# A change to a kernel

A Trainium2 kernel in Tile. Each change is traced through the code before it is run; then its result is given, and at the end why.

## The inputs

From the reference program:

~~~python
D_MODEL = 1024
BATCH = 1
SEQ = 512
DEPTH = 1
GRID_W = 64
CTX_LEN = 256
POOL_GROUPS = 4
POOL_WINDOWS = (2, 4, 8, 16)
POOL_WIDTH = D_MODEL
POOL_GROUP_DIM = POOL_WIDTH // POOL_GROUPS
M_HEADS = 4
M_HEAD_DIM = D_MODEL // M_HEADS
M_WIDTH = M_HEADS * M_HEAD_DIM
CONV_W = 3
CHUNK = 128
D_FF = -(-8 * D_MODEL // (3 * 256)) * 256
N_GATE_COLS = 4 * M_HEADS
IN_COLS = POOL_WIDTH + 4 * M_WIDTH + 2 * D_MODEL + N_GATE_COLS
EPS = 1e-6
kernel_name = "hybrid_pool_mlstm_dit_prefix"
_drawn_inputs = setup_inputs
def setup_inputs(seed: int = 0) -> dict:
    key = jax.random.key(seed)
    ks = jax.random.split(key, 24)
    def nrm(k, shape, scale):
        return jax.random.normal(k, shape, jnp.float32) * scale
    G = POOL_GROUP_DIM
    gi = nrm(ks[11], (DEPTH, 2, M_HEADS), 0.1)
    gf = jnp.linspace(3.0, 6.0, M_HEADS, dtype=jnp.float32) + nrm(ks[12], (DEPTH, 2, M_HEADS), 0.1)
    b_gates = jnp.stack([gi, gf], axis=2).reshape(DEPTH, N_GATE_COLS)
    return {
        "x": nrm(ks[0], (BATCH, SEQ, D_MODEL), 1.0),
        "c": nrm(ks[1], (BATCH, D_MODEL), 1.0),
        "ctx": nrm(ks[2], (BATCH, CTX_LEN, D_MODEL), 1.0),
        "c_ctx": nrm(ks[3], (D_MODEL,), 1.0),
        "norm_mix": 1.0 + nrm(ks[4], (DEPTH, D_MODEL), 0.02),
        "norm_ffn": 1.0 + nrm(ks[5], (DEPTH, D_MODEL), 0.02),
        "norm_final": 1.0 + nrm(ks[6], (D_MODEL,), 0.02),
        "w_ada": nrm(ks[7], (DEPTH, D_MODEL, 6 * D_MODEL), 0.5 * D_MODEL ** -0.5),
        "b_ada": nrm(ks[8], (DEPTH, 6 * D_MODEL), 0.01),
        "w_in": nrm(ks[9], (DEPTH, D_MODEL, IN_COLS), D_MODEL ** -0.5),
        "b_gates": b_gates,
        "conv_w": nrm(ks[13], (DEPTH, CONV_W, 2 * M_WIDTH), CONV_W ** -0.5),
        "conv_b": nrm(ks[14], (DEPTH, 2 * M_WIDTH), 0.01),
        "w_pool": nrm(ks[15], (DEPTH, POOL_GROUPS, G, G), G ** -0.5),
        "pool_scale": 1.0 + nrm(ks[16], (DEPTH, POOL_WIDTH), 0.1),
        "mh_gain": 1.0 + nrm(ks[17], (DEPTH, M_WIDTH), 0.02),
        "w_out": nrm(ks[18], (DEPTH, D_MODEL, D_MODEL), D_MODEL ** -0.5),
        "w_ffn_in": nrm(ks[19], (DEPTH, D_MODEL, 2 * D_FF), D_MODEL ** -0.5),
        "w_ffn_out": nrm(ks[20], (DEPTH, D_FF, D_MODEL), D_FF ** -0.5),
    }
def setup_inputs(seed=0):
    import zlib
    import numpy as np
    out = dict(_drawn_inputs(seed))
    spreads = {}
    factors = {'ctx': 4.666,
     'norm_mix': 8.0,
     'norm_ffn': 8.0,
     'norm_final': 7.788,
     'b_ada': 5.3,
     'conv_w': 12.936,
     'conv_b': 64.0,
     'pool_scale': 3.336,
     'mh_gain': 64.0,
     'c_ctx': 4.465}
    for name, (base, spread) in spreads.items():
        noise = np.random.default_rng([zlib.crc32(name.encode()), seed]).standard_normal(out[name].shape)
        drawn = base * np.exp(spread * noise) if base else spread * noise
        out[name] = __import__('jax').numpy.asarray(drawn.astype(out[name].dtype))
    for name, factor in factors.items():
        out[name] = (out[name] * factor).astype(out[name].dtype)
    return out
~~~

## The kernel

This version passes the check below.

~~~python
import math
from contextlib import ExitStack
import numpy as np
import concourse.bass as bass
import concourse.tile as tile
from concourse import mybir
from concourse._compat import with_exitstack
F32 = mybir.dt.float32
F32R = mybir.dt.float32r
AF = mybir.ActivationFunctionType
ALU = mybir.AluOpType
PSUM = bass.MemoryType.PSUM
DRAM = bass.MemoryType.DRAM
P = 128
D = 1024
KT = D // P
T = 512
TC = 256
NTOK = (T + TC) // P
H = 4
DH = 256
DFF = 2816
FT = DFF // P
EPS = 1e-6
NEG = -1.0e30
NG = 16
BUFS = {"a": 24, "tmp": 7, "kq": 11, "E": 6, "Sp": 10, "m": 7, "pm": 4, "act1": 34, "act2": 10, "x1": 8}
LINE = 256
NEXT = 16
WMAX = KT // 2 * (DH + NG)
PBW = 15 * 71
FIRST = (24, 40, 25, 41, 8, 9)
C_NM, C_NF, C_NFIN = 0, 8, 16
C_CW, C_CB = 24, 72
C_PS, C_MG, C_C, C_CC, C_BA = 88, 96, 104, 112, 120
NPAR = 168
U0, Q0, K0, O0, G5, G6 = 0, 8, 16, 24, 32, 40
WARM = (27, 2, 0, 1, 0)
NOSYNC = mybir.DependencyInfo(mybir.DependencyClass.NoSync, mybir.DependencyReason.DATA)
@with_exitstack
def layer_kernel(ctx: ExitStack, tc, xT, cT, w0, w1, wv0, wv, wada_a, wada_b, par, crow, bg, wpool,
                 wout, wffi, wffo, icnt, consts, out):
    nc = tc.nc
    V = nc.vector
    cnt = [0]
    pools, homes, stacks = {}, {}, {}
    def open_pool(name, tags, side="left"):
        st = ExitStack()
        p = st.enter_context(tc.tile_pool(name=name, bufs=1, side=side, reuse_waits="tile"))
        pools[name] = p
        for t in tags:
            homes[t] = p
        stacks[name] = st
    def close_pool(name):
        stacks.pop(name).close()
    def tl(tag, shape, dtype=F32, bufs=1, align=None):
        cnt[0] += 1
        return homes[tag].tile(shape, dtype, name=f"{tag}_{cnt[0]}", tag=tag, bufs=bufs, align_bytes=align)
    def S(tag, dtype=F32):
        return tl(tag, [P, T], dtype, BUFS[tag], LINE)
    ps = ctx.enter_context(tc.tile_pool(name="ps", bufs=4, space=PSUM))
    dram = ctx.enter_context(tc.tile_pool(name="dram", bufs=1, space=DRAM))
    def PS(tag="ps"):
        cnt[0] += 1
        return ps.tile([P, 512], F32, name=f"{tag}{cnt[0]}", tag=tag, bufs=4)
    open_pool("main", ("wr", "wh", "wl", "a", "tmp", "small", "rc", "rc2"))
    open_pool("mix", ("m", "pm", "pa", "pb"), "right")
    open_pool("kqp", ("kq",))
    open_pool("st", ("x", "cx", "ada", "row"))
    def small(shape, nm, dtype=F32, home="small"):
        return homes[home].tile(shape, dtype, name=nm, tag=nm, bufs=1)
    def tanh_half(out_, in_):
        nc.scalar.activation(out_, in_, AF.Tanh, scale=0.5)
    def gated(out_, t, x):
        V.scalar_tensor_tensor(out_, t, 1.0, x, ALU.add, ALU.mult)
    parm = small([P, NPAR], "parm")
    nc.sync.dma_start(parm, par)
    def pcol(base, j):
        return parm[:, base + j:base + j + 1]
    mhalf = small([P, 8], "mhalf")
    V.memset(mhalf, -0.5)
    sil = small([P, KT, 32], "sil")
    V.memset(sil, 0.0)
    warm = small([P, P], "warm", home="x")
    V.memset(warm, 0.0)
    sg, hc = small([P, 16], "sg"), small([P, 16], "hc")
    V.tensor_scalar(hc, parm[:, C_C:C_C + 16], 0.5, None, ALU.mult)
    tanh_half(sg, parm[:, C_C:C_C + 16])
    for j in range(2):
        gated(sil[:, :, j], sg[:, j * 8:(j + 1) * 8], hc[:, j * 8:(j + 1) * 8])
    bsc1 = small([P, KT], "bsc1")
    V.tensor_scalar(bsc1, parm[:, C_BA + 8:C_BA + 16], 1.0, None, ALU.add)
    bnf1 = small([P, KT], "bnf1")
    V.tensor_scalar(bnf1, parm[:, C_BA + 32:C_BA + 40], 1.0, None, ALU.add)
    half_ps = small([P, KT], "half_ps")
    V.tensor_scalar(half_ps, parm[:, C_PS:C_PS + KT], 0.5, None, ALU.mult)
    quarter_mg = small([P, KT], "quarter_mg")
    V.tensor_scalar(quarter_mg, parm[:, C_MG:C_MG + KT], 0.25, None, ALU.mult)
    x_sb = [tl("x", [P, T], F32, KT) for _ in range(KT)]
    for k in range(KT):
        nc.sync.dma_start(x_sb[k], xT[:, k * T:(k + 1) * T])
    ones = small([P, P], "ones")
    nc.sync.dma_start(ones, consts[:, P:2 * P])
    ident = small([P, P], "ident")
    nc.sync.dma_start(ident, consts[:, :P])
    wbank = PS("pat")
    def keep_warm(n, zero):
        for i in range(n):
            nc.tensor.matmul(wbank[:, :zero.shape[-1]], zero, zero, start=True, stop=True)
    keep_warm(WARM[0], warm)
    def wload(src, n, dst=None, skip=0):
        raw = tl("wr", [P, WMAX], F32, 3)
        nc.sync.dma_start(raw[:, :n], src)
        if dst is None:
            wh, wl = (tl(t, [P, WMAX], F32R, 2, LINE)[:, skip:skip + n] for t in ("wh", "wl"))
            nc.scalar.copy(wh, raw[:, :n])
            V.tensor_sub(wl, raw[:, :n], wh.bitcast(F32))
            return [(wh[:, i * P:(i + 1) * P], wl[:, i * P:(i + 1) * P]) for i in range(n // P)], wh, wl
        parts = []
        for c in range(0, n, T):
            m = min(T, n - c)
            h, l = S(dst, F32R), S(dst, F32R)
            nc.scalar.copy(h[:, :m], raw[:, c:c + m])
            V.tensor_sub(l[:, :m], raw[:, c:c + m], h[:, :m].bitcast(F32))
            parts += [(h[:, i * P:(i + 1) * P], l[:, i * P:(i + 1) * P]) for i in range(m // P)]
        return parts, None, None
    def split(src, h, l):
        nc.scalar.copy(h, src)
        V.tensor_sub(l, src, h.bitcast(F32))
        return h, l
    def tsplit(src, tag):
        return split(src, S(tag, F32R), S(tag, F32R))
    def mm3(dst, wparts, aparts, first=True, last=True):
        n = len(wparts)
        for i, ((wh, wl), (ah, al)) in enumerate(zip(wparts, aparts)):
            nc.tensor.matmul(dst, wh, ah, start=first and i == 0, stop=False)
            nc.tensor.matmul(dst, wh, al, start=False, stop=False)
            nc.tensor.matmul(dst, wl, ah, start=False, stop=last and i == n - 1)
    def vload(src, n, i):
        _, wh, wl = wload(src[:, i * 4 * n:(i + 1) * 4 * n], 4 * n, skip=min(NEXT, WMAX - 4 * n))
        return [(wh[:, c * n:(c + 1) * n], wl[:, c * n:(c + 1) * n]) for c in range(4)]
    class SumSq:
        def __init__(self, urgent=()):
            self.q = S("tmp")
            self.urgent = urgent
            self.n = {}
            self.last = {}
        def add(self, src, c):
            n = self.n[c.start] = self.n.get(c.start, 0) + 1
            if n == 1:
                nc.scalar.activation(self.q[:, c], src, AF.Square)
                return
            sq = S("tmp")
            nc.scalar.activation(sq[:, c], src, AF.Square)
            if n == KT and c.start in self.urgent:
                self.last[c.start] = sq
            else:
                V.tensor_add(self.q[:, c], self.q[:, c], sq[:, c])
        def rstd_cols(self, c):
            n = (c.stop - c.start) // P
            bank = PS("pat" if self.free else "ps")
            for i in range(n):
                o = slice(c.start + i * P, c.start + (i + 1) * P)
                terms = [self.q] + [q for s, q in self.last.items() if s == c.start]
                for t, q in enumerate(terms):
                    nc.tensor.matmul(bank[:, 2 * i:2 * i + 2], q[:, o], ones[:, 0:2], start=t == 0, stop=t == len(terms) - 1)
            sd = tl("rc", [P, 4], F32, 2)
            V.tensor_scalar(sd[:, :n], bank[:, :2 * n].rearrange("p (i w) -> p i w", w=2)[:, :, 0], 1.0 / D, EPS,
                            ALU.mult, ALU.add)
            nc.gpsimd.tensor_tensor(sd[:, :n], sd[:, :n], mhalf[:, :n], ALU.pow)
            return sd
        def rstd_rows(self, sd, c):
            n = (c.stop - c.start) // P
            bank = PS("pat" if self.free else "ps")
            for i in range(n):
                nc.tensor.matmul(bank[:, i * P:(i + 1) * P], sd[:, i:i + 1].broadcast_to([P, P]), ident, start=True, stop=True)
            return bank[:, :n * P]
        free = False
    ALL = slice(0, T)
    HALF = (slice(0, T // 2), slice(T // 2, T))
    manual = tc.manual_schedule(engines={mybir.EngineType.PE, mybir.EngineType.Activation, mybir.EngineType.DVE})
    manual.__enter__()
    stx = SumSq((0,))
    for k in range(KT):
        stx.add(x_sb[k], ALL)
    rs_x = S("m")
    mods = small([P, 48], "mods")
    sm = small([P, KT, 2], "sm")
    shm = small([P, KT, 2], "shm")
    def mod_rows(k):
        raw = tl("ada", [P, KT, 256], F32, 3)
        nc.sync.dma_start(raw.rearrange("p k c -> p (k c)"), wada_a[k])
        acc = PS()
        for r in range(2):
            for g in range(4):
                nc.tensor.matmul(acc[32 * g:32 * g + 32, :256], sil[:, 4 * r + g, :], raw[:, 4 * r + g, :],
                                 start=r == 0, stop=r == 1, tile_position=(0, 32 * g))
        rows = S("tmp")
        nc.scalar.copy(rows[:, :256], acc[:, :256])
        return rows
    def mod_cols(k, rows):
        bank = PS()
        for w in range(2):
            nc.tensor.transpose(bank[:, w * P:(w + 1) * P], rows[:, w * P:(w + 1) * P], ident)
        both = tl("rc2", [P, 2, 2], F32, 2)
        V.tensor_reduce(both, bank[:, :2 * P].rearrange("p (w g j) -> p w j g", w=2, g=4)[:, :, 0:2, :],
                        mybir.AxisListType.X, ALU.add)
        V.tensor_scalar(shm[:, k, :], both[:, 0, :], pcol(C_BA, k), None, ALU.add)
        V.tensor_scalar(sm[:, k, :], both[:, 1, :], bsc1[:, k:k + 1], pcol(C_NM, k), ALU.add, ALU.mult)
    def modulate(src, r, scale, shift, h, l, between=None):
        t1 = S("tmp")
        t1 = t1[:, :src.shape[-1]]
        V.scalar_tensor_tensor(t1, src, scale, r, ALU.mult, ALU.mult)
        nc.scalar.activation(h, t1, AF.Identity, bias=shift)
        if between:
            between()
        V.scalar_tensor_tensor(l, t1, shift, h.bitcast(F32), ALU.add, ALU.subtract)
        return h, l
    aT, acT = [], []
    acc0 = [PS("ps" if i < 2 else "pat") for i in range(len(FIRST) - 1)] + [wbank]
    cxt = [tl("cx", [P, T], F32, 4) for _ in range(4)]
    c_sb = [cxt[k // 2][:, (k % 2) * TC:(k % 2 + 1) * TC] for k in range(KT)]
    stc = SumSq()
    rs_c = S("m")
    def ctx_quad(k):
        t, h, l = [], [], []
        for e in range(4):
            if e % 2 == 0:
                tt, hh, ll = S("tmp"), S("a", F32R), S("a", F32R)
            o = e % 2 * TC
            t.append(tt[:, o:o + TC])
            acT.append((hh[:, o:o + TC], ll[:, o:o + TC]))
        for e in range(4):
            V.scalar_tensor_tensor(t[e], c_sb[k + e], sm[:, k + e, 1:2], rs_c[:, :TC], ALU.mult, ALU.mult)
        for e in range(4):
            nc.scalar.activation(acT[k + e][0], t[e], AF.Identity, bias=shm[:, k + e, 1:2])
        for e in range(4):
            V.scalar_tensor_tensor(acT[k + e][1], t[e], shm[:, k + e, 1:2], acT[k + e][0].bitcast(F32),
                                   ALU.add, ALU.subtract)
    w_first = []
    def stage(k, r):
        n = len(FIRST) * P
        raw, wh, wl = tl("wr", [P, WMAX], F32, 3), tl("wh", [P, WMAX], F32R, 2, LINE), tl("wl", [P, WMAX], F32R, 2, LINE)
        nc.sync.dma_start(raw[:, :n], w0[k])
        nc.scalar.copy(wh[:, :n], raw[:, :n])
        aT.append(modulate(x_sb[k], r, sm[:, k, 0:1], shm[:, k, 0:1], S("a", F32R), S("a", F32R),
                           lambda: V.tensor_sub(wl[:, :n], raw[:, :n], wh[:, :n].bitcast(F32))))
        w_first.append([(wh[:, i * P:(i + 1) * P], wl[:, i * P:(i + 1) * P]) for i in range(len(FIRST))])
    def products(k, lo, hi, parts=((0, 0), (0, 1), (1, 0))):
        for i in range(lo, hi):
            for w, x in parts:
                nc.tensor.matmul(acc0[i], w_first[k][i][w], aT[k][x], start=k + w + x == 0, stop=k == KT - 1 and w == 1)
    nf = len(FIRST)
    sd = stx.rstd_cols(ALL)
    keep_warm(WARM[1], warm)
    rows = mod_rows(0)
    keep_warm(WARM[2], warm)
    r = stx.rstd_rows(sd, ALL)
    mod_cols(0, rows)
    stage(0, r)
    keep_warm(WARM[3], warm)
    rows = mod_rows(1)
    keep_warm(WARM[4], warm)
    products(0, 0, nf, ((0, 0),))
    mod_cols(1, rows)
    nc.scalar.copy(rs_x, r)
    stage(1, rs_x)
    for k in range(KT):
        parts = ((0, 0), (0, 1), (1, 0))[0 if k else 1:]
        products(k, 0, nf // 2, parts)
        if k + 2 < KT:
            rows = mod_rows(k + 2)
        products(k, nf // 2, nf, parts)
        if k + 2 < KT:
            mod_cols(k + 2, rows)
            stage(k + 2, rs_x)
        if k < 4:
            nc.sync.dma_start(cxt[k], cT[:, k * 512:(k + 1) * 512])
            for e in range(2):
                stc.add(c_sb[2 * k + e], slice(0, TC))
        if k == 4:
            sd = stc.rstd_cols(slice(0, TC))
        if k == 5:
            nc.scalar.copy(rs_c[:, :TC], stc.rstd_rows(sd, slice(0, TC)))
        if k == KT - 2:
            wv_first = vload(wv0, DH + NG, 0)
        if k in (5, 6):
            ctx_quad(4 * (k - 5))
    manual.__exit__(None, None, None)
    wv_first += vload(wv0, DH + NG, 1)
    acc0 = dict(zip(FIRST, acc0))
    def conv_part(acc, n, j, dsts=None):
        y = S("tmp")
        nc.scalar.activation(y[:, :n], acc[:, :n], AF.Identity, bias=pcol(C_CB, j), scale=pcol(C_CW, 16 + j))
        V.scalar_tensor_tensor(y[:, 1:n], acc[:, 0:n - 1], pcol(C_CW, j), y[:, 1:n], ALU.mult, ALU.add)
        V.scalar_tensor_tensor(y[:, 0:n - 1], acc[:, 1:n], pcol(C_CW, 32 + j), y[:, 0:n - 1], ALU.mult, ALU.add)
        s = S("tmp")
        tanh_half(s[:, :n], y[:, :n])
        gated(y[:, :n], s[:, :n], y[:, :n])
        return split(y[:, :n], *dsts) if dsts else tsplit(y, "kq")
    def lat_tile(idx):
        if idx in acc0:
            return acc0[idx]
        acc = PS()
        mm3(acc, wload(w1[idx], D)[0], aT)
        return acc
    def crow_setup():
        t = tl("pb", [P, PBW], F32, 2)
        nc.sync.dma_start(crow_s, crow.broadcast_to([P, D]))
        tanh_half(t[:, :D], crow_s)
        gated(crow_s, t[:, :D], crow_s)
    def queries(h):
        return [conv_part(lat_tile(Q0 + 2 * h + dk), T, 2 * h + dk) for dk in range(2)]
    def keys(h):
        ks = []
        kch, kcl = S("kq", F32R), S("kq", F32R)
        for dk in range(2):
            w = wload(w1[K0 + 2 * h + dk], D, None if h else "Sp")[0]
            acc, acc2 = PS(), PS()
            mm3(acc[:, :TC], w, acT)
            mm3(acc2, w, aT)
            o = dk * TC
            ch, cl = conv_part(acc, TC, KT + 2 * h + dk, (kch[:, o:o + TC], kcl[:, o:o + TC]))
            lh, ll = conv_part(acc2, T, KT + 2 * h + dk)
            ks.append([(a[:, i * P:(i + 1) * P], b[:, i * P:(i + 1) * P])
                       for a, b, m in ((ch, cl, 2), (lh, ll, 4)) for i in range(m)])
        return ks
    def pooled(j):
        w = (2, 4, 8, 16)[j // 2]
        acc = lat_tile(U0 + j)
        R, W0 = 8, 64
        lw, rw = w // 2, w // 2 - 1
        wid = W0 + lw + rw
        rl, rr = (lw, rw) if w <= 8 else (0, 0)
        def view(t, r, c):
            return t[:, :r * c].rearrange("p (r c) -> p r c", r=r)
        def pb(r, c):
            return view(tl("pb", [P, PBW], F32, 2), r, c)
        u3 = acc.rearrange("p (r c) -> p r c", r=R)
        n = R + rl + rr
        A = view(tl("pa", [P, PBW]), n, wid)
        nc.gpsimd.memset(A, 0.0)
        nc.scalar.copy(A[:, rl:rl + R, lw:lw + W0], u3)
        steps = [1] + [2 ** (i + 1) for i in range({2: 0, 4: 1, 8: 2, 16: 3}[w])]
        cur = A
        if w <= 8:
            for st in steps:
                B = pb(n - st, wid)
                V.tensor_add(B, cur[:, 0:n - st, :], cur[:, st:n, :])
                cur, n = B, n - st
        else:
            while n > 1:
                B = pb(n // 2, wid)
                V.tensor_add(B, cur[:, 0:n // 2, :], cur[:, n // 2:n, :])
                cur, n = B, n // 2
        cw = wid
        for st in steps:
            B = pb(n, cw - st)
            V.tensor_add(B, cur[:, :, 0:cw - st], cur[:, :, st:cw])
            cur, cw = B, cw - st
        ic = S("tmp")
        nc.sync.dma_start(ic, icnt[j // 2:j // 2 + 1, :].broadcast_to([P, T]))
        mean = S("tmp")
        m3 = mean.rearrange("p (r c) -> p r c", r=R)
        i3 = ic.rearrange("p (r c) -> p r c", r=R)
        V.tensor_mul(m3, cur if n == R else cur.broadcast_to([P, R, W0]), i3)
        V.tensor_sub(m3, m3, A[:, rl:rl + R, lw:lw + W0])
        return tsplit(mean, "pm")
    def pool_mix(g, pp):
        parts, _, _ = wload(wpool[g], 2 * DH)
        ys = []
        for e in range(2):
            acc = PS()
            mm3(acc, [parts[2 * i + e] for i in range(2)], pp)
            y1 = S("tmp")
            nc.scalar.activation(y1, acc, AF.Copy, scale=half_ps[:, 2 * g + e:2 * g + e + 1])
            ys.append(y1)
        return ys
    def tanh_tile(idx, tag):
        s = S(tag)
        tanh_half(s, lat_tile(idx))
        return s
    def mgate(j):
        s = tanh_tile(O0 + j, "m")
        V.tensor_scalar(s, s, 1.0, None, ALU.add)
        mgs[j] = s
        yield
        gated(s, tanh_tile(G6 + j, "tmp"), s)
        yield
    mgs = [None] * KT
    def mgate_all(j):
        for _ in mgate(j):
            pass
    def late_mod(lo, hi):
        for i in range(lo, hi):
            wa = tl("pb", [P, PBW], F32, 2)
            nc.sync.dma_start(wa[:, :D], wada_b[i])
            V.scalar_tensor_tensor(wa[:, :D], wa[:, :D], 0.5, crow_s, ALU.mult, ALU.mult,
                                   accum_out=mods[:, i:i + 1])
    crow_s = small([P, D], "crow_s", home="pa")
    close_pool("st")
    open_pool("att", ("vh", "vl", "Sp", "E", "gate"))
    maskF, maskB = (small([P, P], n, home="gate") for n in ("maskF", "maskB"))
    for i, t in ((2, maskF), (3, maskB)):
        nc.sync.dma_start(t, consts[:, i * P:(i + 1) * P])
    cst = S("tmp")
    nc.sync.dma_start(cst, consts[:, 4 * P:8 * P])
    triU, triL, sel127, sel0 = (cst[:, i * P:(i + 1) * P] for i in range(4))
    def atok(i):
        src = acT if i < 2 else aT
        i -= 0 if i < 2 else 2
        return [(h[:, i * P:(i + 1) * P], l[:, i * P:(i + 1) * P]) for h, l in src]
    bgt = small([P, NG], "bgt", home="gate")
    nc.sync.dma_start(bgt, bg.broadcast_to([P, NG]))
    gif = small([P, 2, 2, 6, H], "gif", home="gate")
    def values(h, wp=None):
        n = DH + NG if h == 0 else DH
        if wp is None:
            wp = vload(wv[h - 1], n, 0) + vload(wv[h - 1], n, 1)
        vh = tl("vh", [P, NTOK, DH + 2], F32R)
        vl = tl("vl", [P, NTOK, DH + 2], F32R)
        nc.gpsimd.memset(vh[:, :, DH:DH + 1].bitcast(F32), 1.0)
        nc.gpsimd.memset(vh[:, :, DH + 1:DH + 2].bitcast(F32), 0.0)
        nc.gpsimd.memset(vl[:, :, DH:DH + 2].bitcast(F32), 0.0)
        accs = {}
        for i, half in ((2, 0), (3, 0), (4, 0), (2, 1), (3, 1), (4, 1), (5, 0), (5, 1), (0, 0), (0, 1), (1, 0), (1, 1)):
            if half == 0:
                accs[i] = PS()
            acc = accs[i]
            for kk in range(4 * half, 4 * half + 4):
                (wh, wl), (ah, al) = wp[kk], atok(i)[kk]
                nc.tensor.matmul(acc[:, :n], ah, wh, start=kk == 0, stop=False)
                nc.tensor.matmul(acc[:, :n], ah, wl, start=False, stop=False)
                nc.tensor.matmul(acc[:, :n], al, wh, start=False, stop=kk == KT - 1)
            if half == 0:
                continue
            if h == 0:
                gsrc = acc[:, DH:DH + NG].rearrange("p (d c h) -> p d c h", d=2, c=2)
                bsrc = bgt.rearrange("p (d c h) -> p d c h", d=2, c=2)
                for d, j in ((0, i), (1, 1 - i if i < 2 else 7 - i)):
                    V.tensor_add(gif[:, :, d, j, :], gsrc[:, d], bsrc[:, d])
            nc.scalar.copy(vh[:, i, :DH], acc[:, :DH])
            V.tensor_sub(vl[:, i, :DH], acc[:, :DH], vh[:, i, :DH].bitcast(F32))
        return vh, vl
    NGC = 2 * 6 * H
    def gates():
        def E(nm, shape=(P, 2, 6, H)):
            return small(list(shape), nm, home="gate")
        def flat(t):
            return t.rearrange("p d j h -> p (d j h)")
        gi, gf = flat(gif[:, 0]), flat(gif[:, 1])
        ab, u, w, w2, pl, lf = (E(n, (P, NGC)) for n in ("g_ab", "g_u", "g_w", "g_w2", "g_pl", "g_lf"))
        V.scalar_tensor_tensor(ab, gf, -1.0, gf, ALU.mult, ALU.max)
        nc.scalar.activation(u, ab, AF.Exp, scale=-1.0)
        V.tensor_scalar(w, u, 2.0, None, ALU.add)
        V.reciprocal(w, w)
        V.tensor_mul(w, w, u)
        V.tensor_mul(w2, w, w)
        V.tensor_scalar(pl, w2, 1.0 / 15.0, None, ALU.mult)
        for c in (13.0, 11.0, 9.0, 7.0, 5.0, 3.0):
            V.scalar_tensor_tensor(pl, pl, 1.0 / c, w2, ALU.add, ALU.mult)
        V.scalar_tensor_tensor(pl, pl, 1.0, w, ALU.add, ALU.mult)
        V.tensor_scalar(lf, gf, 0.0, None, ALU.min)
        V.scalar_tensor_tensor(lf, pl, -2.0, lf, ALU.mult, ALU.add)
        yield
        hn = NGC // 2
        acc = PS("pat")
        nc.tensor.matmul(acc[:, 0:hn], triU, lf[:, 0:hn], start=True, stop=True)
        nc.tensor.matmul(acc[:, hn:NGC], triL, lf[:, hn:NGC], start=True, stop=True)
        b = E("g_b")
        V.tensor_copy(flat(b), acc[:, :NGC])
        acc = PS("pat")
        nc.tensor.matmul(acc[:, :NGC], ones, lf, start=True, stop=True)
        bL = E("g_bL")
        V.tensor_copy(flat(bL), acc[:, :NGC])
        g = E("g_g")
        V.tensor_sub(flat(g), gi, flat(b))
        Ml = E("g_Ml")
        rowmax = S("tmp")
        for d in range(2):
            acc = PS("pat")
            nc.tensor.transpose(acc[:hn, :P], g[:, d].rearrange("p j h -> p (j h)"), ident)
            row = rowmax[:hn, 2 * d * P:(2 * d + 1) * P]
            V.tensor_copy(row, acc[:hn, :P])
            mr = rowmax[:hn, (2 * d + 1) * P:(2 * d + 2) * P]
            a_, b_ = (row, mr) if d == 0 else (row[:, ::-1], mr[:, ::-1])
            V.tensor_tensor_scan(b_, a_, a_, NEG, ALU.max, ALU.max)
            acc = PS("pat")
            nc.tensor.transpose(acc[:, :hn], mr, ident[:hn, :hn])
            V.tensor_copy(Ml[:, d].rearrange("p j h -> p (j h)"), acc[:, :hn])
        acc = PS("pat")
        for d, sel in ((0, sel127), (1, sel0)):
            nc.tensor.matmul(acc[:, d * hn:(d + 1) * hn], sel, Ml[:, d].rearrange("p j h -> p (j h)"),
                             start=True, stop=True)
        MLb = E("g_MLb")
        V.tensor_copy(flat(MLb), acc[:, :NGC])
        m0 = E("g_m0")
        V.memset(m0[:, :, 0, :], 0.0)
        for j in range(5):
            V.tensor_max(m0[:, :, j + 1, :], m0[:, :, j, :], MLb[:, :, j, :])
            V.tensor_add(m0[:, :, j + 1, :], m0[:, :, j + 1, :], bL[:, :, j, :])
        Mr = E("g_Mr")
        V.tensor_max(flat(Mr), flat(m0), flat(Ml))
        nM = E("g_nM", (P, 2, H, 4))
        V.tensor_scalar(nM[:, 0].rearrange("p h j -> p j h"), Mr[:, 0, 2:6, :], -1.0, None, ALU.mult)
        V.tensor_scalar(nM[:, 1].rearrange("p h j -> p j h"), Mr[:, 1, 5:1:-1, :], -1.0, None, ALU.mult)
        acc = PS("pat")
        nc.tensor.transpose(acc[:32, :P], nM.rearrange("p d h j -> p (d h j)"), ident)
        rows = E("g_rows", (32, P))
        V.tensor_copy(rows, acc[:32, :P])
        rd = dram.tile([32, P], F32, name="rd")
        nc.sync.dma_start(rd, rows)
        gx, c1, em = E("g_gx"), E("g_c1"), E("g_em")
        V.tensor_add(flat(gx), flat(g), flat(bL))
        V.tensor_add(flat(c1), flat(m0), flat(bL))
        V.tensor_add(flat(em), flat(b), flat(Mr))
        nc.scalar.activation(flat(em), flat(em), AF.Exp, scale=-1.0)
        G = E("g_G")
        ws = E("g_ws", (P, 2, 2, 4, H))
        for j in range(1, 5):
            V.tensor_copy(G[:, :, j - 1, :], g[:, :, j - 1, :])
            for d in range(2):
                V.tensor_add(G[:, d, 0:j, :], G[:, d, 0:j, :], bL[:, d, j - 1:j, :].broadcast_to([P, j, H]))
            if j in (2, 4):
                wj = ws[:, (j - 2) // 2]
                for d in range(2):
                    V.tensor_sub(wj[:, d, 0:j, :], G[:, d, 0:j, :], m0[:, d, j:j + 1, :].broadcast_to([P, j, H]))
                    nc.scalar.activation(wj[:, d, 0:j, :], wj[:, d, 0:j, :], AF.Exp)
                    V.tensor_scalar(wj[:, d, 0:j, :], wj[:, d, 0:j, :], 1.0 / 64.0, None, ALU.mult)
        yield dict(g=g, gx=gx, m0=m0, c1=c1, em=em, ws=ws, rd=rd)
    def decays(h, gt, th):
        sa, msk = S("E"), S("tmp")
        nc.sync.dma_start(sa.rearrange("p (d j t) -> p d j t", d=2, j=2),
                          gt["rd"].rearrange("(o d h j) t -> h o d j t", o=1, d=2, h=H)
                          [h][:, :, 2 * th:2 * th + 2, :].broadcast_to([P, 2, 2, P]))
        for d, m in ((0, maskF), (1, maskB)):
            nc.gpsimd.tensor_add(msk[:, d * 256:(d + 1) * 256].rearrange("p (j t) -> p j t", j=2),
                                 sa[:, d * 256:(d + 1) * 256].rearrange("p (j t) -> p j t", j=2),
                                 m.rearrange("p (o t) -> p o t", o=1).broadcast_to([P, 2, P]))
        Es = []
        for d in range(2):
            j0 = 2 + 2 * th if d == 0 else 4 - 2 * th
            def col(nm, j):
                return gt[nm][:, d, j, h:h + 1]
            near, far = (0, 1) if d == 0 else (1, 0)
            blk = lambda t, e: t[:, d * 256 + e * P:d * 256 + (e + 1) * P]
            E = S("E")
            o = {(0, 0): 0, (0, 1): P, (1, 1): 2 * P} if d == 0 else {(0, 0): 0, (1, 0): P, (1, 1): 2 * P}
            for (s_, t_), c in o.items():
                row, bias = ((blk(sa, t_), col("gx", j0)) if s_ != t_ else
                             (blk(msk, t_), col("g", j0 if s_ == near else j0 + 1)))
                nc.scalar.activation(E[:, c:c + P], row, AF.Exp, bias=bias)
            nc.scalar.activation(blk(sa, near), blk(sa, near), AF.Exp, bias=col("m0", j0))
            nc.scalar.activation(blk(sa, far), blk(sa, far), AF.Exp, bias=col("c1", j0))
            Es.append(E)
        return sa, Es
    mT = [None] * KT
    def attention(h, qs, ks, vals, gt, fill):
        vh, vl = vals
        ss, rst = (tl(n, [P, 4], F32, 2) for n in ("ss", "rst"))
        mt = [S("m") for _ in range(2)]
        for e in range(2):
            mT[2 * h + e] = mt[e]
        def scores(th, dec):
            sa, Es = dec
            own = 1 + th
            parts = [[{} for _ in range(NTOK)] for _ in range(2)]
            for pr in (0, 1, 2):
                acc = PS("pat")
                for e in range(2):
                    for dk in range(2):
                        qh, ql = (z[:, th * 256:(th + 1) * 256] for z in qs[dk])
                        kh, kl = ks[dk][2 * pr + e]
                        o = acc[:, e * 256:(e + 1) * 256]
                        nc.tensor.matmul(o, kh, qh, start=dk == 0, stop=False)
                        nc.tensor.matmul(o, kh, ql, start=False, stop=False)
                        nc.tensor.matmul(o, kl, qh, start=False, stop=dk == 1)
                for d in range(2):
                    j0 = 2 + 2 * th if d == 0 else 4 - 2 * th
                    if pr == own:
                        St, n = Es[d], 3 * P
                        cut = ((0, 2 * P, 0), (2 * P, P, 3 * P)) if d == 0 else ((0, P, 0), (P, 2 * P, 2 * P))
                        for c, m, a0 in cut:
                            V.scalar_tensor_tensor(St[:, c:c + m], acc[:, a0:a0 + m], 1.0 / 64.0, St[:, c:c + m],
                                                   ALU.mult, ALU.mult)
                        where = ((0, 0, 0), (0, 1, P), (1, 1, 2 * P)) if d == 0 else ((0, 0, 0), (1, 0, P), (1, 1, 2 * P))
                    elif pr == 0 or (pr < own if d == 0 else pr > own):
                        St, n = S("tmp"), 4 * P
                        for e in range(2):
                            src = 2 * pr + e
                            jp = src if d == 0 else (1 - src if src < 2 else 7 - src)
                            V.scalar_tensor_tensor(St[:, e * 256:(e + 1) * 256], acc[:, e * 256:(e + 1) * 256],
                                                   gt["ws"][:, (j0 - 2) // 2, d, jp, h:h + 1],
                                                   sa[:, d * 256:(d + 1) * 256], ALU.mult, ALU.mult)
                        where = tuple((e, t, e * 256 + t * P) for e in range(2) for t in range(2))
                    else:
                        continue
                    Sh, Sl = S("Sp", F32R), S("Sp", F32R)
                    split(St[:, :n], Sh[:, :n], Sl[:, :n])
                    for e, t, c in where:
                        parts[d][2 * pr + e][t] = (Sh[:, c:c + P], Sl[:, c:c + P])
            return parts
        def apply(th, parts):
            hs = []
            for t in range(2):
                i = 2 * th + t
                av, rec = [], []
                for d in range(2):
                    acc = PS("pat")
                    srcs = [s for s in range(NTOK) if t in parts[d][s]]
                    for n, s in enumerate(srcs):
                        sh_, sl_ = parts[d][s][t]
                        o = acc[:, :DH + 2]
                        nc.tensor.matmul(o, sh_, vh[:, s, :], start=n == 0, stop=False)
                        nc.tensor.matmul(o, sh_, vl[:, s, :], start=False, stop=False)
                        nc.tensor.matmul(o, sl_, vh[:, s, :], start=False, stop=n == len(srcs) - 1)
                    r = tl("rec", [P, 1], F32, 6)
                    j = 2 + i if d == 0 else 5 - i
                    V.tensor_max(r, acc[:, DH:DH + 1], gt["em"][:, d, j, h:h + 1])
                    V.scalar_tensor_tensor(r, acc[:, DH:DH + 1], -1.0, r, ALU.mult, ALU.max)
                    V.reciprocal(r, r)
                    av.append(acc)
                    rec.append(r)
                hb = S("tmp")
                nc.scalar.activation(hb[:, :DH], av[1][:, :DH], AF.Copy, scale=rec[1])
                hh = hb[:, DH:2 * DH]
                V.scalar_tensor_tensor(hh, av[0][:, :DH], rec[0], hb[:, :DH], ALU.mult, ALU.add)
                nc.scalar.activation(hb[:, :DH], hh, AF.Square, accum_out=ss[:, i:i + 1])
                hs.append(hh)
            c2 = slice(2 * th, 2 * th + 2)
            V.tensor_scalar(ss[:, c2], ss[:, c2], 1.0 / DH, EPS, ALU.mult, ALU.add)
            nc.gpsimd.tensor_tensor(rst[:, c2], ss[:, c2], mhalf[:, :2], ALU.pow)
            for t in range(2):
                V.tensor_scalar(hs[t], hs[t], rst[:, 2 * th + t:2 * th + t + 1], None, ALU.mult)
            return th, hs
        def turn(th, hs):
            tp = PS("pat")
            for t in range(2):
                for e in range(2):
                    nc.tensor.transpose(tp[:, e * 256 + t * P:e * 256 + (t + 1) * P], hs[t][:, e * P:(e + 1) * P], ident)
            for e in range(2):
                nc.scalar.activation(mt[e][:, th * 256:(th + 1) * 256], tp[:, e * 256:(e + 1) * 256], AF.Copy,
                                     scale=quarter_mg[:, 2 * h + e:2 * h + e + 1])
        p0 = scores(0, decays(h, gt, 0))
        dec = decays(h, gt, 1)
        next(fill)
        a0 = apply(0, p0)
        p1 = scores(1, dec)
        next(fill)
        turn(*a0)
        a1 = apply(1, p1)
        return lambda: turn(*a1)
    for t in ("ss", "rst", "rec"):
        homes[t] = homes["pa"]
    yd = dram.tile([6, P, T], F32, name="yd")
    ylast = []
    def finish(j, y1, mg):
        V.tensor_mul(mg, mg, mT[j])
        V.tensor_add(y1, y1, mg)
        if j < 6:
            nc.sync.dma_start(yd[j], y1)
        else:
            ylast.append(y1)
    ys = [None] * KT
    def y_split(j):
        y = S("tmp")
        nc.sync.dma_start(y, yd[j])
        ys[j] = tsplit(y, "act1")
    crow_setup()
    for h in range(H):
        tg = None
        if h == 0:
            mgate_all(0)
            mgate_all(1)
            q_ = queries(0)
        v = values(h, None if h else wv_first)
        if h == 0:
            gen = gates()
            next(gen)
            k_ = keys(0)
            gt = next(gen)
            tg = [tanh_tile(G5 + e, "m") for e in range(2)]
        rest = attention(h, q_, k_, v, gt, mgate((2, 3, 4, 6)[h]))
        if h == H - 1:
            close_pool("att")
            close_pool("kqp")
            open_pool("late1", ("act1",))
            for j in range(6):
                y_split(j)
        pp = [pooled(2 * h + e) for e in range(2)]
        if h == 0:
            q1 = queries(1)
        rest()
        if h > 1:
            mgate_all(2 * h + 1)
        if tg is None and h < H - 1:
            tg = [tanh_tile(G5 + 2 * h + e, "tmp") for e in range(2)]
        yb = pool_mix(h, pp)
        if h == H - 1:
            tg = [tanh_tile(G5 + 2 * h + e, "tmp") for e in range(2)]
        for e in range(2):
            gated(yb[e], tg[e], yb[e])
            finish(2 * h + e, yb[e], mgs[2 * h + e])
        if h < H - 1:
            q_, k_ = queries(h + 1) if h else q1, keys(h + 1)
        late_mod(16 + 11 * (h - 1), min(48, 16 + 11 * h)) if h else None
    lb = small([P, 32], "lb")
    V.tensor_add(lb, mods[:, 16:48], parm[:, C_BA + 16:C_BA + 48])
    g1, sh2, g2 = lb[:, 0:8], lb[:, 8:16], lb[:, 24:32]
    V.tensor_scalar(g2, g2, 0.5, None, ALU.mult)
    sc2 = small([P, 8], "sc2")
    V.tensor_add(sc2, mods[:, 32:40], bnf1)
    V.tensor_mul(sc2, sc2, parm[:, C_NF:C_NF + 8])
    for j in (6, 7):
        ys[j] = tsplit(ylast[j - 6], "act1")
    close_pool("mix")
    open_pool("late2", ("x1", "act2"), "right")
    def half(parts, c):
        return [(h[:, c], l[:, c]) for h, l in parts]
    st1 = SumSq((T // 2,))
    SumSq.free = True
    x1 = []
    for j in range(KT):
        xr = S("x1")
        nc.sync.dma_start(xr, xT[:, j * T:(j + 1) * T])
        x1.append(xr)
    def proj_out(j, w, c, acc=None):
        if acc is None:
            acc = PS()
            mm3(acc[:, c], w, half(ys, c))
        V.scalar_tensor_tensor(x1[j][:, c], acc[:, c], g1[:, j:j + 1], x1[j][:, c], ALU.mult, ALU.add)
        for c_ in ((c,) if c != ALL else HALF):
            st1.add(x1[j][:, c_], c_)
    NW = 4
    accs = []
    for j in range(2):
        accs.append((PS(), wload(wout[j], D)[0]))
        mm3(accs[j][0], accs[j][1][:6], ys[:6], last=False)
    for j, (acc, w) in enumerate(accs):
        mm3(acc, w[6:], ys[6:], first=False)
        proj_out(j, None, ALL, acc)
    for j in range(2, NW):
        proj_out(j, wload(wout[j], D)[0], ALL)
    wo = {j: wload(wout[j], D, "act1")[0] for j in range(NW, KT)}
    hp = [(S("a", F32R), S("a", F32R)) for _ in range(KT)]
    def ffn_norm(sd, c):
        r = st1.rstd_rows(sd, c)
        for k in range(KT):
            modulate(x1[k][:, c], r, sc2[:, k:k + 1], sh2[:, k:k + 1], hp[k][0][:, c], hp[k][1][:, c])
    act = []
    def ffn_pair(j, c, wg, wu, dst, between=None):
        accg, accu = PS(), PS()
        mm3(accg[:, c], wg, half(hp, c))
        s = S("tmp")
        tanh_half(s[:, c], accg[:, c])
        gated(s[:, c], s[:, c], accg[:, c])
        r = between() if between else None
        mm3(accu[:, c], wu, half(hp, c))
        V.tensor_mul(s[:, c], s[:, c], accu[:, c])
        split(s[:, c], dst[0][:, c], dst[1][:, c])
        return r
    def act_tiles(j):
        t = "act2" if j >= 17 else "act1"
        act.append((S(t, F32R), S(t, F32R)))
        return act[j]
    for j in range(NW, KT):
        proj_out(j, wo[j], HALF[0])
    proj_out(NW, wo[NW], HALF[1])
    sd = st1.rstd_cols(HALF[0])
    proj_out(NW + 1, wo[NW + 1], HALF[1])
    ffn_norm(sd, HALF[0])
    for j in range(NW + 2, KT):
        proj_out(j, wo[j], HALF[1])
    first = []
    for j in range(2):
        d = "act1" if j else None
        first.append((wload(wffi[2 * j], D, d)[0], wload(wffi[2 * j + 1], D, d)[0], act_tiles(j)))
    sd = ffn_pair(0, HALF[0], *first[0], lambda: st1.rstd_cols(HALF[1]))
    ffn_norm(sd, HALF[1])
    ffn_pair(1, HALF[0], *first[1])
    for j in range(2):
        ffn_pair(j, HALF[1], *first[j])
    for j in range(2, FT):
        wg, wu = wload(wffi[2 * j], D)[0], wload(wffi[2 * j + 1], D)[0]
        ffn_pair(j, ALL, wg, wu, act_tiles(j))
    st2 = SumSq((T // 2,))
    def ffn_out(j, c, w, after_first=None):
        acc = PS()
        for c0, wp in w():
            if c0 and after_first:
                after_first = after_first()
            mm3(acc[:, c], wp, half(act[c0:c0 + len(wp)], c), first=c0 == 0, last=c0 + len(wp) == FT)
        V.scalar_tensor_tensor(x1[j][:, c], acc[:, c], g2[:, j:j + 1], x1[j][:, c], ALU.mult, ALU.add)
        for c_ in ((c,) if c != ALL else HALF):
            st2.add(x1[j][:, c_], c_)
    def wchunks(j, dst=None):
        for c0 in range(0, FT, KT):
            n = min(KT, FT - c0)
            yield c0, wload(wffo[j][:, c0 * P:(c0 + n) * P], n * P, dst)[0]
    for j in range(6):
        ffn_out(j, ALL, lambda: wchunks(j))
    wl_ = {j: list(wchunks(j, "a")) for j in (6, 7)}
    def final(i, sd):
        c = HALF[i]
        r = st2.rstd_rows(sd, c)
        for j in range(0, KT, 2):
            if j % 4 == 0:
                raw = tl("wr", [P, WMAX], F32, 3)[:, :2 * T].rearrange("p (j t) -> p j t", j=4)
            for e in range(2):
                V.scalar_tensor_tensor(raw[:, j % 4 + e, :], x1[j + e][:, c], pcol(C_NFIN, j + e), r, ALU.mult, ALU.mult)
            nc.sync.dma_start(out.rearrange("p (j t) -> p j t", j=KT)[:, j:j + 2, c], raw[:, j % 4:j % 4 + 2, :])
    for j in (6, 7):
        ffn_out(j, HALF[0], lambda: wl_[j])
    ffn_out(6, HALF[1], lambda: wl_[6])
    sd = st2.rstd_cols(HALF[0])
    ffn_out(7, HALF[1], lambda: wl_[7], lambda: final(0, sd))
    final(1, st2.rstd_cols(HALF[1]))
    for n in ("late2", "late1", "main"):
        close_pool(n)
def _cols(w, n=P):
    K, N = w.shape
    return np.ascontiguousarray(w.reshape(K // P, P, N // n, n).transpose(2, 1, 0, 3)).reshape(N // n, P, K // P * n)
def _col(v):
    return v.reshape(-1, P).T
def _consts():
    i = np.arange(P)
    s, t = i[:, None], i[None, :]
    z = np.zeros((P, P), np.float32)
    sel127, sel0 = z.copy(), z.copy()
    sel127[127] = 1
    sel0[0] = 1
    return np.concatenate([np.eye(P), z + 1, np.where(s <= t, 0, NEG), np.where(s >= t, 0, NEG),
                           s <= t, s >= t, sel127, sel0], 1).astype(np.float32)
def _icnt():
    out = []
    for w in (2, 4, 8, 16):
        def cnt(n):
            t = np.arange(n)
            return np.clip(t + w // 2, 0, n) - np.clip(t - w // 2, 0, n)
        out.append((1.0 / (cnt(8)[:, None] * cnt(64)[None, :])).reshape(-1))
    return np.stack(out).astype(np.float32)
def kernel(**inputs):
    import concourse.bacc as _bacc
    import concourse.tile as _tile
    from concourse.bass_utils import run_bass_kernel_spmd as _run
    a = {k: np.asarray(v) for k, v in inputs.items()}
    w_in = a["w_in"][0]
    wa = a["w_ada"][0]
    vcols = w_in[:, 3 * D:4 * D]
    gates = w_in[:, 7 * D:]
    def vblock(w):
        return np.ascontiguousarray(w.reshape(KT, P, -1).transpose(1, 0, 2)).reshape(P, -1)
    main = np.concatenate([w_in[:, 0:3 * D], w_in[:, 4 * D:7 * D]], 1)
    early = wa[:, :2 * D].reshape(KT, P, 2, KT, P).transpose(3, 1, 0, 2, 4).reshape(KT, P, KT * 2 * P)
    w1 = _cols(main)
    w0 = w1[list(FIRST)].reshape(len(FIRST), P, KT, P).transpose(2, 1, 0, 3).reshape(KT, P, -1)
    par = np.concatenate([_col(a["norm_mix"][0]), _col(a["norm_ffn"][0]), _col(a["norm_final"]),
                          _col(a["conv_w"][0][0]), _col(a["conv_w"][0][1]), _col(a["conv_w"][0][2]),
                          _col(a["conv_b"][0]), _col(a["pool_scale"][0]), _col(a["mh_gain"][0]),
                          _col(a["c"][0]), _col(a["c_ctx"]), _col(a["b_ada"][0])], 1)
    ffi = _cols(a["w_ffn_in"][0]).reshape(2, FT, P, D).transpose(1, 0, 2, 3).reshape(2 * FT, P, D)
    arrays = {
        "xT": a["x"][0].T.reshape(KT, P, T).transpose(1, 0, 2).reshape(P, -1),
        "cT": a["ctx"][0].T.reshape(KT, P, TC).transpose(1, 0, 2).reshape(P, -1),
        "w0": w0,
        "w1": w1,
        "wv0": vblock(np.concatenate([vcols[:, :DH], gates], 1)),
        "wv": np.stack([vblock(vcols[:, h * DH:(h + 1) * DH]) for h in range(1, H)]),
        "wada_a": early,
        "wada_b": wa.T.reshape(48, P, D),
        "par": par,
        "crow": a["c"].reshape(1, D),
        "bg": a["b_gates"].reshape(1, NG),
        "wpool": a["w_pool"][0].reshape(4, 2, P, DH).transpose(0, 2, 1, 3).reshape(4, P, 2 * DH),
        "wout": _cols(a["w_out"][0]),
        "wffi": ffi,
        "wffo": _cols(a["w_ffn_out"][0]),
        "icnt": _icnt(),
        "consts": _consts(),
    }
    arrays = {f"in_{k}": np.ascontiguousarray(v) for k, v in arrays.items()}
    nc = _bacc.Bacc("TRN2", target_bir_lowering=False, num_devices=1)
    args = [nc.dram_tensor(k, v.shape, mybir.dt.from_np(v.dtype), kind="ExternalInput").ap() for k, v in arrays.items()]
    args.append(nc.dram_tensor("out_0", (P, KT * T), F32, kind="ExternalOutput").ap())
    with _tile.TileContext(nc) as tc:
        layer_kernel(tc, *args)
    r = _run(nc, [arrays], core_ids=[0])
    o = np.asarray(r.results[0]["out_0"])
    return np.ascontiguousarray(o.reshape(P, KT, T).transpose(2, 1, 0)).reshape(1, T, D)
~~~

## The check

Each version is built for the chip and then run in the instruction-level simulator with its race detector on. The run must end, and the outputs must be finite and agree with the reference within bounds. A version can fail by a data race, a semaphore race, a deadlock, NaN or inf, wrong values, a read of memory that it has not written, or a refusal by the build. The simulator fills memory that was never written with NaN and refuses most reads of bytes that still belong to an earlier tile. Tile gives a tile its slot at its first write; tiles of one tag take their slots in the order in which the code first writes them, while other ready work may be reordered; a deadlock over slots is found when the kernel is built. The race detector takes semaphore waits and drains, with what follows from them, as order. Queue order serves between TensorE's matmuls and transposes, except in the row-tile case below; on another engine it does not order a compute instruction's write after an earlier compute instruction's read, whatever the distance. It also counts as data races, when nothing orders them, two engines on one PSUM bank and 32-partition quadrant, reads included; two matmuls from different row tiles of one tiling mode into one bank and quadrant; and two Pool instructions in which different Q7 cores both read or both write the same 16 partitions, the cores being counted from each operand's start partition. A wait on an engine's compute instruction covers its earlier compute instructions. Most reads of SBUF or PSUM bytes last written under another tensor's name are refused, padding included.

## Change 1, to the kernel above

~~~diff
--- before.py
+++ after.py
@@ -26,7 +26,7 @@
 NG = 16
 BUFS = {"a": 24, "tmp": 7, "kq": 11, "E": 6, "Sp": 10, "m": 7, "pm": 4, "act1": 34, "act2": 10, "x1": 8}
 LINE = 256
-NEXT = 16
+NEXT = 48
 WMAX = KT // 2 * (DH + NG)
 PBW = 15 * 71
 FIRST = (24, 40, 25, 41, 8, 9)
@@ -99,7 +99,9 @@
     x_sb = [tl("x", [P, T], F32, KT) for _ in range(KT)]
     for k in range(KT):
         nc.sync.dma_start(x_sb[k], xT[:, k * T:(k + 1) * T])
-    ones = small([P, P], "ones")
+    ones, mean_d = small([P, P], "ones"), small([P, 2], "mean_d")
+    V.memset(mean_d, 1.0 / D)
+    ones_d = mean_d[:, 0:1].broadcast_to([P, P])
     nc.sync.dma_start(ones, consts[:, P:2 * P])
     ident = small([P, P], "ident")
     nc.sync.dma_start(ident, consts[:, :P])
@@ -156,25 +158,15 @@
                 self.last[c.start] = sq
             else:
                 V.tensor_add(self.q[:, c], self.q[:, c], sq[:, c])
-        def rstd_cols(self, c):
-            n = (c.stop - c.start) // P
-            bank = PS("pat" if self.free else "ps")
-            for i in range(n):
-                o = slice(c.start + i * P, c.start + (i + 1) * P)
-                terms = [self.q] + [q for s, q in self.last.items() if s == c.start]
-                for t, q in enumerate(terms):
-                    nc.tensor.matmul(bank[:, 2 * i:2 * i + 2], q[:, o], ones[:, 0:2], start=t == 0, stop=t == len(terms) - 1)
-            sd = tl("rc", [P, 4], F32, 2)
-            V.tensor_scalar(sd[:, :n], bank[:, :2 * n].rearrange("p (i w) -> p i w", w=2)[:, :, 0], 1.0 / D, EPS,
-                            ALU.mult, ALU.add)
-            nc.gpsimd.tensor_tensor(sd[:, :n], sd[:, :n], mhalf[:, :n], ALU.pow)
-            return sd
-        def rstd_rows(self, sd, c):
-            n = (c.stop - c.start) // P
-            bank = PS("pat" if self.free else "ps")
-            for i in range(n):
-                nc.tensor.matmul(bank[:, i * P:(i + 1) * P], sd[:, i:i + 1].broadcast_to([P, P]), ident, start=True, stop=True)
-            return bank[:, :n * P]
+        def mean(self, c):
+            bank = PS("pat" if self.free else "ps")[:, :c.stop - c.start]
+            terms = [self.q] + [q for s, q in self.last.items() if s == c.start]
+            for t, q in enumerate(terms):
+                nc.tensor.matmul(bank, ones_d, q[:, c], start=t == 0, stop=t == len(terms) - 1)
+            return bank
+        def rstd(self, bank, dst):
+            V.tensor_scalar(dst, bank, EPS, -0.5, ALU.add, ALU.mult)
+            return dst
         free = False
     ALL = slice(0, T)
     HALF = (slice(0, T // 2), slice(T // 2, T))
@@ -251,19 +243,18 @@
             for w, x in parts:
                 nc.tensor.matmul(acc0[i], w_first[k][i][w], aT[k][x], start=k + w + x == 0, stop=k == KT - 1 and w == 1)
     nf = len(FIRST)
-    sd = stx.rstd_cols(ALL)
+    sd = stx.mean(ALL)
     keep_warm(WARM[1], warm)
     rows = mod_rows(0)
     keep_warm(WARM[2], warm)
-    r = stx.rstd_rows(sd, ALL)
+    stx.rstd(sd, rs_x)
     mod_cols(0, rows)
-    stage(0, r)
+    stage(0, rs_x)
     keep_warm(WARM[3], warm)
     rows = mod_rows(1)
     keep_warm(WARM[4], warm)
     products(0, 0, nf, ((0, 0),))
     mod_cols(1, rows)
-    nc.scalar.copy(rs_x, r)
     stage(1, rs_x)
     for k in range(KT):
         parts = ((0, 0), (0, 1), (1, 0))[0 if k else 1:]
@@ -279,9 +270,9 @@
             for e in range(2):
                 stc.add(c_sb[2 * k + e], slice(0, TC))
         if k == 4:
-            sd = stc.rstd_cols(slice(0, TC))
+            sd = stc.mean(slice(0, TC))
         if k == 5:
-            nc.scalar.copy(rs_c[:, :TC], stc.rstd_rows(sd, slice(0, TC)))
+            stc.rstd(sd, rs_c[:, :TC])
         if k == KT - 2:
             wv_first = vload(wv0, DH + NG, 0)
         if k in (5, 6):
@@ -744,7 +735,7 @@
     wo = {j: wload(wout[j], D, "act1")[0] for j in range(NW, KT)}
     hp = [(S("a", F32R), S("a", F32R)) for _ in range(KT)]
     def ffn_norm(sd, c):
-        r = st1.rstd_rows(sd, c)
+        r = st1.rstd(sd, S("tmp")[:, c])
         for k in range(KT):
             modulate(x1[k][:, c], r, sc2[:, k:k + 1], sh2[:, k:k + 1], hp[k][0][:, c], hp[k][1][:, c])
     act = []
@@ -766,7 +757,7 @@
     for j in range(NW, KT):
         proj_out(j, wo[j], HALF[0])
     proj_out(NW, wo[NW], HALF[1])
-    sd = st1.rstd_cols(HALF[0])
+    sd = st1.mean(HALF[0])
     proj_out(NW + 1, wo[NW + 1], HALF[1])
     ffn_norm(sd, HALF[0])
     for j in range(NW + 2, KT):
@@ -775,7 +766,7 @@
     for j in range(2):
         d = "act1" if j else None
         first.append((wload(wffi[2 * j], D, d)[0], wload(wffi[2 * j + 1], D, d)[0], act_tiles(j)))
-    sd = ffn_pair(0, HALF[0], *first[0], lambda: st1.rstd_cols(HALF[1]))
+    sd = ffn_pair(0, HALF[0], *first[0], lambda: st1.mean(HALF[1]))
     ffn_norm(sd, HALF[1])
     ffn_pair(1, HALF[0], *first[1])
     for j in range(2):
@@ -802,7 +793,7 @@
     wl_ = {j: list(wchunks(j, "a")) for j in (6, 7)}
     def final(i, sd):
         c = HALF[i]
-        r = st2.rstd_rows(sd, c)
+        r = st2.rstd(sd, S("tmp")[:, c])
         for j in range(0, KT, 2):
             if j % 4 == 0:
                 raw = tl("wr", [P, WMAX], F32, 3)[:, :2 * T].rearrange("p (j t) -> p j t", j=4)
@@ -812,9 +803,9 @@
     for j in (6, 7):
         ffn_out(j, HALF[0], lambda: wl_[j])
     ffn_out(6, HALF[1], lambda: wl_[6])
-    sd = st2.rstd_cols(HALF[0])
+    sd = st2.mean(HALF[0])
     ffn_out(7, HALF[1], lambda: wl_[7], lambda: final(0, sd))
-    final(1, st2.rstd_cols(HALF[1]))
+    final(1, st2.mean(HALF[1]))
     for n in ("late2", "late1", "main"):
         close_pool(n)
 def _cols(w, n=P):
~~~

### Trace

**Step 1. The hunks in order.**
- `NEXT` goes from 16 to 48. It feeds `skip` in `vload`, so it moves columns inside the `wh`/`wl` tiles.
- A new tile `mean_d` [128, 2] enters pool `main`, is memset to 1/D, and gives `ones_d`, a [128, 128] step-0 view.
- `rstd_cols` and `rstd_rows` become `mean` (matmul of `ones_d` with `q` into one PSUM bank) and `rstd` (one Vector instruction from PSUM to SBUF). Tag `rc` loses its use.
- The first block now writes `rs_x` directly, and the Scalar copy into it goes.
- The ctx block writes `rs_c[:, :TC]` from Vector, and its Scalar copy goes.
- `ffn_norm` and `final` put the statistic in an `S("tmp")` slice. The callers use `mean`.

**Step 2. Does `skip` stay inside the tile?** `WMAX` = 4·272 = 1088. For n = 272, 4n = 1088 and skip = min(48, 0) = 0. For n = 256, 4n = 1024 and skip = min(48, 64) = 48, so columns 48..1071 are used. Scalar writes `wh` and Vector writes `wl` over exactly that slice, and `vload` returns subslices of it. Columns 0..47 are never read. The slice closes with `[:, skip:skip + n]`.

**Step 3. Is `mean_d` written before use?** `V.memset(mean_d, 1.0 / D)` covers both columns, under that name, before any `mean`. The view reads column 0 only. It is 8 bytes per partition before padding, and the two `rc` buffers of 16 bytes go away, so space is not in question. `ones` is still loaded by DMA and used in `gates`.

**Step 4. Is the matmul legal and right?** `nc.tensor.matmul(bank, ones_d, q[:, c], ...)` takes a stationary of 128 × 128 F32 with K = 128, a moving operand of 128 × 512 F32 for `ALL` and 128 × 256 for a half. The Trainium skill's PSUM page limits a matmul output to one bank, 512 fp32 columns; 512 fits exactly. The stationary's later dimension steps 0 elements along a partition, and dim 0 steps one row, which fits the rule that partitions come from dim 0. Output row m, column n is the sum over k of q[k, n]/1024, the same on all 128 rows.

The terms need counting. `stx` has urgent start 0: the eighth square is kept in `last[0]` and is the second term. `stc` has none, so one term with start and stop both true. `st1` and `st2` have urgent start 256: `HALF[0]` has one term, `HALF[1]` two. Each of the terms is summed over 128 partitions, and together they hold eight squares per partition, so the bank holds the mean over 1024 features. Correct so far.

**Step 5. Do PSUM slots still turn over?** In the manual block the `ps` tag has four slots. `acc0[0]` and `acc0[1]` hold two. The ctx bank is written at k = 4 and is now held until `stc.rstd` at k = 5, so one slot remains for `mod_rows(7)` and then `mod_cols(7)`. The `mod_rows` accumulator is read by `nc.scalar.copy(rows[:, :256], ...)`, and the transposes need `rows` anyway, so the slot frees before the next write must go. `V.tensor_reduce` frees the `mod_cols` bank. There is no cycle. Early on, stx needs one `ps` bank where two were used, and it is freed by Vector before `mod_cols(0, rows)`.

**Step 6. Do `tmp` and `m` slots turn over, and are the reads ordered?** `rs_x` is first written by Vector and still before `rs_c`. `stage(0, rs_x)` reads it on Vector and Tile supplies the wait. In `ffn_norm` one `tmp` of seven is held over eight `modulate` calls, each taking one more `tmp` released in turn; st1's `q` and its `last` tile, with one `ffn_pair` scratch, stay under seven. In `final` the held `tmp` is read by `scalar_tensor_tensor` only, and `final` adds no other `tmp`. During `final(0, ...)`, st2's `q`, the held slice and a square for column half 1 fit. In `stage(0, r)` and `ffn_norm`, `modulate` previously had `r` in PSUM and now has two SBUF inputs, both starting at partition 0, so they share a quadrant.

**Step 7. What does `rstd` compute?** The line is `V.tensor_scalar(dst, bank, EPS, -0.5, ALU.add, ALU.mult)`. Under the order used elsewhere, `1.0 / D, EPS, ALU.mult, ALU.add`, the first operation takes the first scalar and the second takes the second. So dst = (mean + 1e-6) · (−0.5). The removed path raised mean + EPS to the power in `mhalf`, −0.5, by `ALU.pow`. Is a power taken anywhere afterwards? `stage`, `ctx_quad`, `modulate` and `final` all multiply by the value as it stands, and the remaining `ALU.pow` is in `apply`, on `ss`. Nothing restores it.

With numbers: x has mean square near 1, so the factor is −0.5 in place of 1.0. ctx is scaled by 4.666, mean square near 21.8, so the factor is −10.9 in place of 0.214. The shift `shm` is added unflipped, and convolution and gates are nonlinear, so no later sign cancels this.

**Step 8. Does it stay finite?** Normalised ctx times a norm gain of 8 has size about 400. Gate preactivations of that size can make `em` overflow in exp at ctx positions, but `apply` reads `em` only at j = 2..5, the latent chunks. There the input gate is of order 4, and b + Mr is at least that gate value, so `em` stays finite. Decay exponents are at most about zero by the running max.

Even with x1 after the mixer as large as 30, its factor would be near −500, the FFN input about 1e5, the products about 1e10, the second mean square about 1e19, and the final product about 1e29 to 1e30. That is below the fp32 limit of 3.4e38. The output is then finite but enormous, where a normalised value times about 7.8 belongs. An infinity in unread `em` columns is possible; whether the run objects to it cannot be told from the printed lines.

**Step 9. Weighing.** The space, slot, bank and operand questions closed. The certain fault, on every schedule, is `ALU.mult` where the exponent was meant: all four normalisations are wrong, and the last scales the output directly. The outputs should come out finite and far off the reference. A report of an infinity along the way, through `em` at ctx tokens, is the second possibility. Forecast: wrong values.

Verdict before the run: it gives wrong values (chance of passing: 2 in 100).

### Result

The version produced NaN or inf.

~~~text
NonfiniteError: dt.float32@g_em_1141_set:[[48, 128], [1, 48]]_acted has 272 nonfinite elements, 4.427083333333334%
~~~

## Trying a fix

Steps 7 and 8 found this: `rstd` multiplies by -0.5 where the removed path raised to that power. The message's 272 nonfinite elements of `g_em_1141`, 128 partitions by 48 columns, fit step 8's exp overflow. The second operation in `rstd` must be a power, which serves every caller.

~~~diff
--- before.py
+++ after.py
@@ -166,5 +166,5 @@
             return bank
         def rstd(self, bank, dst):
-            V.tensor_scalar(dst, bank, EPS, -0.5, ALU.add, ALU.mult)
+            V.tensor_scalar(dst, bank, EPS, -0.5, ALU.add, ALU.pow)
             return dst
         free = False
~~~

The factor becomes (mean + EPS) to the power -0.5 at all four normalisations, as before the change, so the gates return to their old size and the exp in `em` stays finite. Slots, waits and operands do not move, and the build already passed. The new risk is the power itself: the printed kernel runs `ALU.pow` only on gpsimd, never in a Vector `tensor_scalar`. A fault after `gates` could also have been hidden. Both look unlikely. Chance of passing: 90 in 100.

The patched version was refused by the build.

~~~text
DOES NOT COMPILE: (TensorScalarPtr: I-201)Source Kernel "kernel:"File "kernel.py",line 168 [INTERNAL_ERROR] [NCC_IXCG864] ISA check failed
 6# 0x000055A885A9659B in bin/walrus_driver
[cut]
~~~

### A second try, on top of the first

The first try's cause is not disproved, since nothing ran; its patch fell short. The build names `TensorScalarPtr: I-201` and "line 168", and reports "ISA check failed" under NCC_IXCG864; the trace is cut. Counting from the file header is not possible here, but line 168 likely is the `V.tensor_scalar` of `rstd`, the only line that the try changed: with `ALU.mult` the same line built and ran as far as `gates`. So the Vector engine's `tensor_scalar` does not take `ALU.pow` there. The power has to come from a form that the kernel already builds, `nc.gpsimd.tensor_tensor` with `mhalf`, which `apply` uses and `rstd_cols` used. Pool cannot read PSUM, so Vector first adds `EPS` into the SBUF tile `dst`, and Pool then raises it in place. Column 0 of `mhalf`, spread by a zero step, fits both widths, 512 and 256. The mean by `ones_d` stays.

~~~diff
--- before.py
+++ after.py
@@ -166,5 +166,6 @@
             return bank
         def rstd(self, bank, dst):
-            V.tensor_scalar(dst, bank, EPS, -0.5, ALU.add, ALU.pow)
+            V.tensor_scalar(dst, bank, EPS, None, ALU.add)
+            nc.gpsimd.tensor_tensor(dst, dst, mhalf[:, 0:1].broadcast_to([P, dst.shape[-1]]), ALU.pow)
             return dst
         free = False
~~~

Vector alone reads the bank and frees it as before, and Tile makes Pool wait for Vector and every reader of `dst` wait for Pool. The in-place power is the old form with up to 512 columns in place of 4, so no tile or slot is added. The new risk is the zero-step innermost operand on Pool, printed so far only for Vector and the stationary operand. A fault past `gates` that no run has yet reached is the other doubt. Chance of passing: 88 in 100.

The patched version passed the check.

The run confirms that the power by `mhalf` on Pool ends the overflow, builds with the zero-step operand and gives values within bounds; the patched version was not run on a chip. It cures the fault. It gives up the single Vector instruction of `rstd`, since a Pool step follows again. The second cause says "Counting from the file header is not possible here"; change 1's hunk header, `+158,15`, puts that `V.tensor_scalar` at 168. It also says that a zero-step innermost operand is printed for Vector; the zero steps of Vector's tensor operands, as of `bL` in `gates`, lie in a middle dimension, and Pool already takes such a one in `decays`, so before this patch only the stationary operand had an innermost one.

## Why change 1 failed

A normalisation divides by the root of the mean square, so the statistic has to be raised to −0.5. A factor proportional to the mean square enlarges data whose mean square is well above 1, as that of `ctx` is, and here it also flips the sign. The exponent of `em` is −(b + Mr), and it stays small only while gate preactivations are of normal size. Before the change, `ALU.pow` with `mhalf` on Pool gave the true factor. Here the check counted an infinity in the intermediate tile `em`, the result of a Scalar activation, as a failure.

The runs add a second rule: the build refuses `ALU.pow` as the second operation of this Vector `tensor_scalar`, while Pool's `tensor_tensor` takes it.

A chip would be harmed by the failing version: `apply` never reads ctx columns of `em`, but by the code every `SumSq` normalisation, the output's included, is wrong there too (not run).

The trace in hindsight. Step 7 found the fault and Step 8 even named `em` overflowing at ctx positions. The error is Step 8's close, "whether the run objects to it cannot be told from the printed lines", carried into Step 9 as second choice. The printed check lists NaN or inf as a failure apart from wrong values and does not confine it to outputs. An unread infinity can therefore count. The message names no columns, but with Step 8's bound, which keeps j = 2..5 finite, its infinities lie in the unread ones. And `em` is formed long before any output is compared.

Step 8 also called the overflow only possible. With ctx gate values of size about 400, `gi` below −88 is common, and at the first token scanned, where `m0` = 0, `b + Mr` is only the larger of `gi` and `b`, and `b` is itself often hundreds below zero.

The wrong values named in Step 9 as the main fault follow from the same line; the patched version does not have them.

To carry over. When a normalisation's power is replaced by another operation, carry the oversized scale forward to the first `Exp` whose exponent can become large and positive, and count an overflow there as the failure met first, even in columns nobody reads, since this check fails on an inf in the result of a Scalar activation.
